# A change to a kernel

A Trainium2 kernel in raw Bass. Each change is traced through the code before it is run; then its result is given, and at the end why.

## The inputs

From the reference program:

~~~python
D_MODEL = 2048
BATCH = 1
SEQ = 256
DEPTH = 2
S5_WIDTH = D_MODEL // 2
S5_GROUP = 16
S5_GROUPS = S5_WIDTH // S5_GROUP
S5_STATE = 64
DA_HEADS = 8
DA_HEAD_DIM = 64
DA_V_DIM = 2 * DA_HEAD_DIM
DA_WIDTH = DA_HEADS * DA_V_DIM
E_IN = 2 * S5_WIDTH + 4 * DA_WIDTH
E_OUT = S5_WIDTH + DA_WIDTH
FOX_HEADS = 16
FOX_HEAD_DIM = D_MODEL // FOX_HEADS
FOX_WIDTH = FOX_HEADS * FOX_HEAD_DIM
O_IN = 4 * FOX_WIDTH + FOX_HEADS
Q_BLOCK = 128
N_EVEN = (DEPTH + 1) // 2
N_ODD = DEPTH // 2
EPS = 1e-6
kernel_name = "hybrid_s5_diffattn_fox_block"
~~~

The reference program's inputs, by name, type and shape:

~~~text
x: float32 [1, 256, 2048]
e_norm: float32 [1, 2048]
e_w_in: float32 [1, 2048, 6144]
e_w_out: float32 [1, 2048, 2048]
s5_lambda_re: float32 [1, 64, 64]
s5_lambda_im: float32 [1, 64, 64]
s5_log_dt: float32 [1, 64]
s5_b_re: float32 [1, 64, 64, 16]
s5_b_im: float32 [1, 64, 64, 16]
s5_c_re: float32 [1, 64, 16, 64]
s5_c_im: float32 [1, 64, 16, 64]
s5_d: float32 [1, 1024]
s5_w_glu: float32 [1, 1024, 1024]
s5_b_glu: float32 [1, 1024]
da_q_norm: float32 [1, 128]
da_k_norm: float32 [1, 128]
da_lambda_q1: float32 [1, 64]
da_lambda_k1: float32 [1, 64]
da_lambda_q2: float32 [1, 64]
da_lambda_k2: float32 [1, 64]
da_out_norm: float32 [1, 128]
o_norm: float32 [1, 2048]
o_w_in: float32 [1, 2048, 8208]
o_b_f: float32 [1, 16]
o_w_out: float32 [1, 2048, 2048]
fox_q_norm: float32 [1, 128]
fox_k_norm: float32 [1, 128]
~~~

## The kernel

This version passes the check below. Parts that the changes do not touch are left out, as marked.

~~~python
from contextlib import ExitStack
import math
import numpy as np
import concourse.bass as bass
from concourse import mybir
F32 = mybir.dt.float32
F32R = mybir.dt.float32r
I32 = mybir.dt.int32
ALU = mybir.AluOpType
ACT = mybir.ActivationFunctionType
AX = mybir.AxisListType
P = 128
T = 256
NT = T // P
D = 2048
KT = D // P
CW = 512
UK = 2
UNITS = KT // UK
RING = 4
LEAD = 3
S5W = 1024
CT = S5W // P
GP = 32
GPI = 8
DA_PAIRS = 4
FOX_PAIRS = 8
HD = 128
EPS = 1e-6
FAR = 1e30
MAGIC = 1.5 * 2.0 ** 23
TWO_PI = 2.0 * math.pi
PI_A = 6.28125
PI_B = float(np.float32(round((TWO_PI - PI_A) * 2.0 ** 17) / 2.0 ** 17))
PI_C = float(np.float32(TWO_PI - PI_A - PI_B))
SIN_SCALE = 6.283185
CH_S5 = 0
CH_DA = CH_S5 + 4
CH_GLU = CH_DA + 2 * DA_PAIRS
CH_OUT0 = CH_GLU + 1
CH_FOX = CH_OUT0 + D // CW
CH_OUT1 = CH_FOX + 2 * FOX_PAIRS
CH_END = CH_OUT1 + D // CW
FREE_DA = 2
FREE_FOX = FREE_DA + DA_PAIRS
FREE_OUT1 = FREE_FOX + FOX_PAIRS
SCR, CON = 13192, 2246
LAMBDA_INIT = 0.8 - 0.6 * math.exp(-0.3 * 0)
DA_LINKS, FOX_LINKS, DA_POOL_LINKS, FOX_POOL_LINKS = 29, 6, 20, 2
MAT_UNIT = 18
X_SLOT = [2 * g for g in range(GPI)]
Y_SLOT = [2 * g + 5 for g in range(GPI)]
QKT_SLOT = [1, 2]
SC_SLOT = {0: [3, 4, 5, 6], 1: [3, 5]}
EXP_SLOT = {0: [5, 5, 6, 7], 1: [4, 6]}
PT_SLOT = [7, 9]
PV_SLOT = [8, 11]
YT_SLOT = [12, 14]
WITH_GLU = {0: (1, 2), 1: (3,), 2: (4,), 3: (5, 6), 4: (7, 8), 5: (9,), 6: (10,), 7: (11,)}
AFTER_GLU = {0: (12, 13), 1: (14,)}
WITH_OUT1 = {0: (1, 2), 1: (3, 4), 2: (5, 6), 3: (7, 8), 4: (9, 10), 5: (11, 12), 6: (13, 14)}
OUT0_KT = (8, 10, 12, 0, 2, 4, 6, 14)
class Count:
    def __init__(self, sem):
        self.sem, self.base, self.local, self.it, self.per = sem, 0, 0, None, 0
    def enter(self, it, per):
        self.it, self.per, self.local = it, per, 0
    def leave(self, trips):
        assert self.local == self.per, (self.local, self.per)
        self.base += self.per * trips
        self.it, self.local = None, 0
    def inc(self, ins):
        ins.then_inc(self.sem, 1)
        if self.it is None:
            self.base += 1
        else:
            self.local += 1
        return ins
    def value(self):
        return self.base if self.it is None else self.it * self.per + (self.base + self.local)
def build(nc, d, out_dram):
    ctx = ExitStack()
    with ctx:
        def sb(name, shape, dt=F32):
            return ctx.enter_context(nc.sbuf_tensor(name, shape, dt))
        def sem(name):
            return ctx.enter_context(nc.semaphore(name))
        raw = sb("raw", [P, RING, UK * CW])
        wh = sb("wh", [P, RING, UK * CW], F32R)
        wl = sb("wl", [P, RING, UK * CW], F32R)
        xh = sb("xh", [P, KT, T], F32R)
        xl = sb("xl", [P, KT, T], F32R)
        yh = sb("yh", [P, KT, T], F32R)
        yl = sb("yl", [P, KT, T], F32R)
        res = sb("res", [P, NT, D])
        uz = sb("uz", [P, KT, T])
        scr = sb("scr", [P, SCR])
        con = sb("con", [P, CON])
        used = {"scr": 0, "con": 0}
        def carve(name, *shape, parts=P):
            buf = scr if name == "scr" else con
            n = int(np.prod(shape))
            at = used[name]
            used[name] += n
            assert used[name] <= (SCR if name == "scr" else CON), (name, used[name])
            v = buf[0:parts, at:at + n]
            if len(shape) == 2:
                v = v.rearrange("p (a b) -> p a b", a=shape[0])
            if len(shape) == 3:
                v = v.rearrange("p (a b c) -> p a b c", a=shape[0], b=shape[1])
            return v
        ident = carve("con", P)
        ones = carve("con", P)
        upto = carve("con", P)
        dist = carve("con", 3 * P)
        mask = carve("con", 3 * P)
        steps = carve("con", T)
        rbc = carve("con", T)
        colp = carve("con", 53)
        lamv = carve("con", 4, 64)
        small = carve("con", 256)
        e_col, o_col, d_col, bg_col = colp[:, 0:16], colp[:, 16:32], colp[:, 32:40], colp[:, 40:48]
        g_qk = (colp[:, 48:50], colp[:, 50:52])
        g_dao = colp[:, 52:53]
        def small_at(a, n):
            return small[:, a:a + n]
        ssq = small_at(0, 2)
        r_tok = small_at(2, 2)
        expo = small_at(4, 16)
        par = small_at(20, 2)
        nlam = small_at(22, 1)
        lt = small_at(23, 4)
        slope = small_at(27, 2)
        bf = small_at(29, 16)
        ss1 = small_at(45, 8).rearrange("p (t n) -> p t n", t=2)
        nmax = small_at(53, 8)
        lsum = small_at(61, 8)
        rec = small_at(69, 8)
        sso = small_at(77, 4)
        rno = small_at(81, 4)
        ssn = small_at(85, 16)
        rnn = small_at(101, 16)
        cq = small_at(117, 4)
        mag_st = small_at(121, GPI)
        r2_tok = small_at(145, 2)
        junk1 = small_at(160, 5)
        pint = small_at(150, 1)
        ssr = small_at(152, 2)
        half_pi = small_at(154, 1)
        magic, eps = small_at(155, 1), small_at(156, 2)
# ... lines 151 to 184 left out
        ldt_in = carve("scr", 2, parts=GP)
        b_n = carve("scr", 2, GP, 16)
        c_n = carve("scr", 2, CT, 64)
        bt = [carve("scr", GP, 16) for _ in range(4)]
        bd = carve("scr", 2, GP, 32)
# ... lines 190 to 203 left out
        bank = [ctx.enter_context(nc.psum_tensor(f"bank{i}", [P, CW], F32)) for i in range(8)]
# ... lines 205 to 211 left out
        x_in = [sem(f"x_in{k}") for k in range(4)]
        rows_in, par_in, bc_in, s5_in, wf_in, res_in = (sem(n) for n in
            ("rows_in", "par_in", "bc_in", "s5_in", "wf_in", "res_in"))
        out_done = sem("out_done")
        pool_const, tile_ps, tile_hi, tile_lo = (sem(n) for n in
# ... lines 217 to 243 left out
        def head_no(layer, a, h):
            return 2 * a + h + (2 * DA_PAIRS if layer else 0)
        def score_no(layer, a, k):
            return (4 * DA_PAIRS + 2 * a if layer else 4 * a) + k
        def place(eng, at):
            return at if isinstance(at, int) else eng.snap(at)
        def unit_rows(w, kt0, n=UK):
            return w.rearrange("(k p) n -> p k n", p=P)[:, kt0:kt0 + n, :]
        block = ctx.enter_context(nc.Block())
        @block.sync
        def _(sp):
            def load(c, j, src):
                dst = raw[:, j % RING, :]
                if len(src.shape) == 3:
                    sp.dma_start(dst.rearrange("p (k n) -> p k n", k=src.shape[1]), src).then_inc(raw_in[j % RING], 32)
                else:
                    dst = dst.rearrange("p (k b n) -> p k b n", k=UK, b=2)
                    for k in range(UK):
                        sp.dma_start(dst[:, k, :, :], src[:, k, :, :]).then_inc(raw_in[j % RING], 16)
            def chunk(c, cols, rot_kt=0):
                for j in range(UNITS):
                    src = cols(j)
                    if isinstance(c, int):
                        if UNITS * c + j >= RING:
                            sp.wait_ge(lo_done, UNITS * c + j - RING + 1)
                    load(c, j, src)
            w_e, w_eo, w_o, w_oo, w_g = d["e_w_in"][0], d["e_w_out"][0], d["o_w_in"][0], d["o_w_out"][0], d["s5_w_glu"][0]
            def s5_cols(j):
                if c == 0 and j < 4:
                    q = slice(j * CW, (j + 1) * CW)
                    sp.dma_start(res[:, :, q], d["x"][0].rearrange("(t p) n -> p t n", p=P)[:, :, q]).then_inc(x_in[j], 16)
                return unit_rows(w_e, UK * j)[:, :, CW * c:CW * (c + 1)]
            for c in range(4):
                chunk(CH_S5 + c, s5_cols)
            def pair_cols(w, base, width, j, at):
                v = unit_rows(w, UK * j)[:, :, base:base + 2 * width]
                return v.rearrange("p k (b s) -> p k b s", b=2)[:, :, :, bass.ds(at, 2 * HD)]
            def steps_of(w, base, width, ch, trips):
                for c in (0, 1):
                    chunk(ch + c, lambda j: pair_cols(w, base + 2 * width * c, width, j, 0))
                with sp.Fori(1, trips) as i:
                    at = sp.snap(i * (2 * HD))
                    for c in (0, 1):
                        for j in range(UNITS):
                            need = sp.snap(i * (2 * UNITS) + (UNITS * (ch + c) + j - RING + 1))
                            sp.wait_ge(lo_done, need)
                            load(None, j, pair_cols(w, base + 2 * width * c, width, j, at))
# ... lines 291 to 302 left out
        def _(pe):
            def unit_ready(c, j):
                pe.wait_ge(lo_done, (c * UNITS) + (j + 1))
# ... lines 306 to 335 left out
            def chunk_start(pair, free):
                pe.wait_ge(acc_free[pair], free + 1)
# ... lines 338 to 370 left out
            def p_turn(layer, a, h):
                n = head_no(layer, a, h)
                pe.wait_ge(p_ready, n + 1)
                if h == 0:
                    pe.wait_ge(qkt_sb, head_no(layer, a, 1) + 1)
                else:
                    pe.wait_ge(pt_sb, n)
                for b in range(3):
                    mm = nc.tensor.transpose(trb[:, b * P:(b + 1) * P],
                                             s_sb[:, 2 * h, b * P:(b + 1) * P], ident)
                mm.then_inc(pt_ps, 1)
# ... lines 382 to 394 left out
            def y_turn(layer, a, h):
                n = head_no(layer, a, h)
                pe.wait_ge(y_ready, n + 2)
                if h == 0:
                    pe.wait_ge(pt_sb, head_no(layer, a, 1) + 1)
                else:
                    pe.wait_ge(yt_lo, n + 1)
                for t in range(NT):
                    mm = nc.tensor.transpose(trb[:, t * P:(t + 1) * P], y_o[:, h, t, :], ident)
                mm.then_inc(yt_ps, 1)
# ... lines 405 to 418 left out
            def s5_in_x(i, j):
                c, q = j // 4, j % 4
                if j == 0:
                    pe.wait_ge(staged, i + 1)
                if not (isinstance(i, int) and i == 0 and j == 0):
                    pe.wait_ge(x_read, i * GPI + j)
                for r in range(2):
                    mm = nc.tensor.matmul(xb[:, r * T:(r + 1) * T], lb_st[32 * q:32 * q + 32, c, r, :],
                                          u_st[32 * q:32 * q + 32, c, :], start=True, stop=True)
                mm.then_inc(x_ps, 1)
            def s5_out_y(i, j):
                c, q = j // 4, j % 4
                pe.wait_ge(h_done, i * GPI + (j + 1))
                if j == 0:
                    pe.wait_ge(staged_c, i + 1)
                if j == 0 and not (isinstance(i, int) and i == 0):
                    pe.wait_ge(y_read, i)
                for r in range(2):
                    mm = nc.tensor.matmul(yb[32 * q:32 * q + 32, c * T:(c + 1) * T],
                                          cd_st[:, r, c, 32 * q:32 * q + 32], hs[j % 4][:, r, :],
                                          start=r == 0, stop=r == 1)
                mm.then_inc(y_ps, 1)
# ... lines 441 to 443 left out
            def tiles(b):
                if b % 2 == 0:
                    pe.wait_ge(x_in[b // 2], 16)
                if b >= 2:
                    pe.wait_ge(tile_lo, 2 * (b - 1))
                for e in range(2):
                    for t in range(NT):
                        kt = 2 * b + e
                        mm = nc.tensor.transpose(bank[4 + b % 2][:, e * T + t * P:e * T + (t + 1) * P],
                                                 res[:, t, kt * P:(kt + 1) * P], ident)
                mm.then_inc(tile_ps, 1)
            def parameters():
                pe.wait_ge(par_in, 16 * 12)
                pe.wait_ge(prm_ld, 1)
                nc.tensor.transpose(xb[:, 64:96], lamr_r, ident[0:GP, 0:GP])
                nc.tensor.transpose(xb[:, 96:128], lami_r, ident[0:GP, 0:GP])
                nc.tensor.transpose(xb[:, 160:197], rows, ident[0:37, 0:37])
                pe.wait_ge(prm_rows, 1)
                nc.tensor.transpose(xb[:, 128:160], ldt_r.rearrange("p a b -> p (a b)"), ident[0:GP, 0:GP])\
                    .then_inc(prm_ps, 1)
            def s5_matrix(m):
                if m >= 2:
                    pe.wait_ge(mat_sb, m - 1)
                if m == 0:
                    pe.wait_ge(bd_done, 1)
                if m == 8:
                    pe.wait_ge(cb_done, 2)
                for r in range(2):
                    src = bd[:, r, 4 * m:4 * m + 4, :].rearrange("p a b -> p (a b)") if m < 8 else (cb, cb2)[r][:, m - 8, :]
                    mm = nc.tensor.transpose(bank[4 + m % 2][:, r * P:(r + 1) * P], src, ident)
                mm.then_inc(mat_ps, 1)
            for b in range(LEAD):
                tiles(b)
            for c in range(4):
                chunk_start(c % 2, c // 2)
                for j in range(UNITS):
# ... lines 480 to 487 left out
                    if c == 1 and j == 1:
                        parameters()
                    if 0 <= c * UNITS + j - MAT_UNIT < 8:
                        s5_matrix(2 * (c * UNITS + j - MAT_UNIT))
                        s5_matrix(2 * (c * UNITS + j - MAT_UNIT) + 1)
            def step(layer, i, ch, use, first, side=None):
                for c in range(2):
# ... lines 495 to 540 left out
                    pe.wait_ge(glu_sig, 4 * n + 4)
                else:
                    pe.wait_ge(x1_done, 2 * (n - 1))
                for j in range(UNITS):
                    if n == 0 and j == 0:
                        pe.wait_ge(yt_lo, 2 * DA_PAIRS - 1)
                    if n == 0 and j == UNITS - 1:
                        pe.wait_ge(yt_lo, 2 * DA_PAIRS + 1)
                    if n == 0 and 3 <= j < UNITS - 1:
                        pe.wait_ge(glu_lo, OUT0_KT[j] + UK)
                    kt = OUT0_KT[j]
                    rows_unit(CH_OUT0 + n, j, (yh, yl), (kt, kt + 1), n % 2)
                    if n == 0:
                        for s in AFTER_GLU.get(j, ()):
                            attention(0, DA_PAIRS - 1, s)
                    if n and j == 2:
                        x1_turn(n - 1)
            def fox_gates():
                pe.wait_ge(wf_lo, 1)
                for kt in range(KT):
                    for x, first, last in ((xh, kt == 0, False), (xl, False, kt == KT - 1)):
                        mm = nc.tensor.matmul(yb[0:32, 0:T], wf2[:, kt, :], x[:, kt, :], start=first, stop=last)
                mm.then_inc(f_ps, 1)
            def fox_turn():
                pe.wait_ge(f_sbuf, 1)
                for t in range(NT):
                    mm = nc.tensor.transpose(yb[:, 400 + 32 * t:432 + 32 * t], f_sb[:, t * P:(t + 1) * P], ident[0:32, 0:32])
                mm.then_inc(f_tps, 1)
            def fox_sums():
                pe.wait_ge(f_ls, 1)
                nc.tensor.matmul(yb[:, 64:80], upto, ls[:, 0, :], start=True, stop=True)
                nc.tensor.matmul(yb[:, 80:96], ones, ls[:, 0, :], start=True, stop=False)
                nc.tensor.matmul(yb[:, 80:96], upto, ls[:, 1, :], start=False, stop=True)
                nc.tensor.matmul(yb[0:16, 128:256], ls[:, 0, :], upto, start=True, stop=True)
                nc.tensor.matmul(yb[0:16, 256:384], ls[:, 0, :], ones, start=True, stop=False)
                nc.tensor.matmul(yb[0:16, 256:384], ls[:, 1, :], upto, start=False, stop=True)\
                    .then_inc(c_ps, 1)
            def side(s):
                if s == 0:
                    x1_turn(3)
                if s == 5:
                    pe.wait_ge(x1_lo, KT)
                if s == 8:
                    fox_gates()
                if s == 9:
                    fox_turn()
                if s == 13:
                    fox_sums()
            pe.wait_ge(x1_lo, 12)
            def fox_first():
                for c in range(2):
                    pe.wait_ge(x1_done, 6 + 2 * c)
                    for j in range(UNITS):
                        s = c * UNITS + j
                        if s == 6:
                            pe.wait_ge(x1_lo, KT)
                        rows_unit(CH_FOX + c, j, (xh, xl), (UK * j, UK * j + 1), c)
                        side(s)
            fox_first()
            with pe.Fori(1, FOX_PAIRS) as i:
                step(1, i, CH_FOX, FREE_FOX, False)
            for n in range(4):
                if n < 2:
                    chunk_start(n, FREE_OUT1)
                else:
                    pe.wait_ge(x1_done, 8 + 2 * (n - 1))
                for j in range(UNITS):
                    if n == 0 and j == 0:
                        pe.wait_ge(yt_lo, 2 * (DA_PAIRS + FOX_PAIRS) - 1)
                    if n == 0 and j == UNITS - 1:
                        pe.wait_ge(yt_lo, 2 * (DA_PAIRS + FOX_PAIRS) + 1)
                    rows_unit(CH_OUT1 + n, j, (yh, yl), (UK * j, UK * j + 1), n % 2)
                    if n == 0:
                        for s in WITH_OUT1.get(j, ()):
                            attention(1, FOX_PAIRS - 1, s)
        def split_hi(act, c, j):
            if j >= UNITS:
                c, j = c + 1, j - UNITS
            act.wait_ge(raw_in[j % RING], c * 64 + (32 * (j // RING) + 32))
            act.wait_ge(unit_used, c * UNITS + (j - RING + 2)) if not (isinstance(c, int) and c * UNITS + j < RING) else None
            nc.scalar.activation(wh[:, j % RING, :], raw[:, j % RING, :], ACT.Copy).then_inc(hi_done, 1)
        def split_lo(dve, c, j):
            if j >= UNITS:
                c, j = c + 1, j - UNITS
            dve.wait_ge(hi_done, c * UNITS + (j + 1))
            nc.vector.tensor_tensor(wl[:, j % RING, :], raw[:, j % RING, :],
                                    wh[:, j % RING, :].bitcast(F32), ALU.subtract).then_inc(lo_done, 1)
        @block.scalar
        def _(act):
            link = act_link.inc
            def bc(src, n):
                return src.rearrange("(a n) -> a n", a=1).to_broadcast([P, n])
            act.dma_start(rows_e, d["e_norm"][0].rearrange("(a n) -> a n", n=P)).then_inc(rows_in, 16)
            small = [(rows[at:at + n, :], d[name][0].rearrange("(a n) -> a n", n=P), par_in) for at, name, n in
                     ((0, "o_norm", 16), (16, "s5_d", 8), (24, "s5_b_glu", 8), (32, "da_q_norm", 1),
                      (33, "da_k_norm", 1), (34, "fox_q_norm", 1), (35, "fox_k_norm", 1), (36, "da_out_norm", 1))]
            small += [(lamr_r, d["s5_lambda_re"][0].rearrange("(a b) p -> a (b p)", b=2), par_in),
                      (lami_r, d["s5_lambda_im"][0].rearrange("(a b) p -> a (b p)", b=2), par_in),
                      (ldt_in, d["s5_log_dt"][0].rearrange("(a b) -> a b", b=2), par_in),
                      (bf, bc(d["o_b_f"][0], 16), par_in)]
            small += [(b_n[:, at, :, :], d[name][0].rearrange("(a b) p h -> (b p) a h", b=2), s5_in)
                      for at, name in ((0, "s5_b_re"), (1, "s5_b_im"))]
            small += [(lamv[:, k, :], bc(d[name][0], 64), bc_in) for k, name in
                      enumerate(("da_lambda_q1", "da_lambda_k1", "da_lambda_q2", "da_lambda_k2"))]
            small += [(c_n[:, at, :, :], d[name][0].rearrange("(a b) h p -> (b h) a p", b=8), s5_in)
                      for at, name in ((0, "s5_c_re"), (1, "s5_c_im"))]
            def tiles_up(b):
                act.wait_ge(tile_ps, b + 1)
                for e in range(2):
                    kt = 2 * b + e
                    nc.scalar.activation(xh[:, kt, :], bank[4 + b % 2][:, e * T:(e + 1) * T],
                                         ACT.Copy, scale=e_col[:, kt:kt + 1]).then_inc(tile_hi, 1)
            def squares(t):
                nc.scalar.activation(junk, res[:, t, :], ACT.Square, accum_out=ssq[:, t:t + 1]).then_inc(ssq_done, 1)
                act.wait_ge(ssq_done, t + 1)
            act.wait_ge(prm_ps, 1)
            nc.scalar.activation(e_col, xb[:, 0:16], ACT.Copy).then_inc(prm_ld, 1)
            act.wait_ge(prm_ld, 1)
            for j in range(LEAD):
                tiles_up(j)
                split_hi(act, 0, j)
            def phases(n, j):
                if isinstance(n, int) and n == 0:
                    act.wait_ge(prm_ang, 3)
                    act.wait_ge(pool_const, 2)
                if not (isinstance(n, int) and n < 2):
                    act.wait_ge(tab_done, n * 2 - 2)
                at, w = place(act, n), ang[j % 2]
                nc.scalar.activation(w, steps, ACT.Identity, scale=phc[:, 3, bass.ds(at, 1)], bias=magic)
                nc.scalar.activation(ph[j % 2], steps, ACT.Copy, scale=phc[:, 0, bass.ds(at, 1)]).then_inc(phase_up, 1)
            def params(c, j):
                if (c, j) == (1, 2):
                    act.wait_ge(prm_ps, 2)
                    nc.scalar.activation(colp[:, 16:53], xb[:, 160:197], ACT.Copy).then_inc(prm_ld, 1)
                if (c, j) == (1, 4):
                    act.wait_ge(prm_ang, 1)
                    nc.scalar.activation(prm[3], prm[2], ACT.Exp).then_inc(prm_exp, 1)
                if (c, j) == (1, 5):
                    act.wait_ge(prm_ang, 2)
                    nc.scalar.activation(mag_all, prm[4], ACT.Exp).then_inc(prm_exp, 1)
                    act.wait_ge(lambda_done, 1)
                    nc.scalar.activation(lt[:, 2:4], lt[:, 0:2], ACT.Exp).then_inc(prm_exp, 1)
                    act.wait_ge(prm_ang, 3)
                    nc.scalar.activation(prm[11], prm[10], ACT.Sin, scale=SIN_SCALE).then_inc(prm_trig, 1)
                    nc.scalar.activation(prm[13], prm[10], ACT.Abs).then_inc(prm_trig, 1)
                    act.wait_ge(prm_trig, 2)
                    nc.scalar.activation(prm[12], prm[13], ACT.Sin, scale=-SIN_SCALE, bias=half_pi).then_inc(prm_trig, 1)
                if 0 <= c * UNITS + j - MAT_UNIT < 8:
                    for m in range(2 * (c * UNITS + j - MAT_UNIT), 2 * (c * UNITS + j - MAT_UNIT) + 2):
                        act.wait_ge(mat_ps, m + 1)
                        o = bank[4 + m % 2][:, 0:2 * P].rearrange("p (r s) -> p r s", r=2)
                        dst = lb[:, m, :, :] if m < 8 else cd[:, :, m - 8, :]
                        nc.scalar.activation(dst, o, ACT.Copy).then_inc(mat_sb, 1)
            for c in range(4):
                for j in range(UNITS):
                    if c == 0 and j + LEAD < UNITS:
                        tiles_up(j + LEAD)
                    split_hi(act, c, j + LEAD)
                    if c == 0:
                        for dst, src, arrived in small[3 * j:3 * j + 3]:
                            act.dma_start(dst, src).then_inc(arrived, 16)
                        if 4 <= j < 4 + NT:
                            squares(j - 4)
                    params(c, j)
                    if (c, j) in ((3, 3), (3, 5)):
                        phases((j - 3) // 2, (j - 3) // 2)
            def gate(s):
                if s == 7:
                    act.wait_ge(acc_free[1], FREE_DA + 1)
                    nc.scalar.activation(uz[:, CT:2 * CT, :], uz[:, CT:2 * CT, :], ACT.Silu).then_inc(silu_done, 1)
            def stage_mag(i):
                if isinstance(i, int) and i == 0:
                    act.wait_ge(prm_exp, 2)
                else:
                    act.wait_ge(scan_done, i * GPI)
                nc.scalar.activation(mag_st, phc[:, 2, bass.ds(place(act, i * GPI), GPI)], ACT.Copy).then_inc(staged_mag, 1)
            def stage_c(i):
                if isinstance(i, int) and i == 0:
                    act.wait_ge(mat_sb, 16)
                else:
                    act.wait_ge(y_ps, i * GPI)
                nc.scalar.activation(cd_st, cd[:, :, bass.ds(place(act, i * 2), 2), :], ACT.Copy).then_inc(staged_c, 1)
            def table(n, j):
                act.wait_ge(ang_done, n + 1)
                if not (isinstance(n, int) and n < 2):
                    act.wait_ge(h_done, n - 1)
                a = ang[j % 2]
                nc.scalar.activation(tab[j % 2][:, 1, :], a, ACT.Sin, scale=SIN_SCALE).then_inc(tab_done, 1)
                link(nc.scalar.activation(a, a, ACT.Abs))
                act.wait_ge(act_link.sem, act_link.value())
                nc.scalar.activation(tab[j % 2][:, 0, :], a, ACT.Sin, scale=-SIN_SCALE, bias=half_pi).then_inc(tab_done, 1)
            def gelus(i):
                act.wait_ge(y_read, i + 1)
                for c in (1, 0):
                    at = uz[:, bass.ds(place(act, i * 2 + c), 1), :].rearrange("p a t -> p (a t)")
                    nc.scalar.activation(at, at, ACT.Gelu_apprx_tanh).then_inc(gelu_done, 1)
                for k, c in enumerate((1, 0)):
                    act.wait_ge(gelu_done, i * 2 + (k + 1))
                    at = bass.ds(place(act, i * 2 + c), 1)
                    nc.scalar.activation(yh[:, at, :], uz[:, at, :], ACT.Copy).then_inc(s5_hi, 1)
            def qk_out(layer, i):
                r = r2_tok if layer else r_tok
                na = DA_PAIRS if layer else 0
                act.wait_ge(unit_used, i * (2 * UNITS) + (UNITS * ((CH_FOX if layer else CH_DA) + 1) + 1))
                if layer and isinstance(i, int):
                    act.wait_ge(r2_done, 1)
                if not (isinstance(i, int) and i == 0 and layer == 0):
                    act.wait_ge(qkt_ps, i * 2 + 2 * na)
                nc.scalar.activation(qk[:, 0, :], acc[0][0][:, :], ACT.Copy, scale=r[:, 0:1])
                nc.scalar.activation(qk[:, 1, :], acc[0][1][:, :], ACT.Copy, scale=r[:, 1:2]).then_inc(acc_free[0], 1)
            def qk_square(layer, i, t):
                na = DA_PAIRS if layer else 0
                first = isinstance(i, int) and i == 0
                act.wait_ge(acc_free[0], i + ((FREE_FOX if layer else FREE_DA) + 2))
                if t or layer or not first:
                    act.wait_ge(qk_ss, i * NT + (NT * na + t))
                if t == 0 and (layer == 0) != first:
                    act.wait_ge(p_ready, (2 * DA_PAIRS if layer else i * 2))
                nc.scalar.activation(s_sb[:, 1:4:2, 0:T], qk[:, t, :].rearrange("p (a b) -> p a b", a=2), ACT.Square)\
                    .then_inc(qk_sq, 1)
            def vz_out(layer, i):
                r = r2_tok if layer else r_tok
                na = DA_PAIRS if layer else 0
                act.wait_ge(unit_used, i * (2 * UNITS) + (UNITS * ((CH_FOX if layer else CH_DA) + 2) + 1))
                if not (isinstance(i, int) and i == 0 and layer == 0):
                    act.wait_ge(y_ready, i * 2 + (2 * na + 1))
                for t in range(NT):
                    nc.scalar.activation(vz[:, t, T:2 * T], acc[1][t][:, T:2 * T], ACT.Silu, scale=r[:, t:t + 1])
                for t in range(NT):
                    ins = nc.scalar.activation(vz[:, t, 0:T], acc[1][t][:, 0:T], ACT.Copy, scale=r[:, t:t + 1])
                ins.then_inc(acc_free[1], 1)
            def qkt_out(layer, a, h):
                act.wait_ge(qkt_ps, head_no(layer, a, h) + 1)
                for b in range(2):
                    ins = nc.scalar.activation(qkt[:, h, b, :], trb[:, b * T:(b + 1) * T], ACT.Copy,
                                               scale=g_qk[layer][:, b:b + 1])
                ins.then_inc(qkt_sb, 1)
            def exps(layer, a, k):
                s = k if layer == 0 else 2 * k
                act.wait_ge(sc_max, score_no(layer, a, k) + 1)
                for t, o, w in ((0, T, P), (1, 0, T)):
                    ins = nc.scalar.activation(s_sb[:, s, o:o + w], s_sb[:, s, o:o + w], ACT.Exp,
                                               bias=nmax[:, 2 * s + t:2 * s + t + 1],
                                               accum_out=lsum[:, 2 * s + t:2 * s + t + 1])
                ins.then_inc(p_exp if layer == 0 else p_ready, 1)
            def pt_out(layer, a, h):
                n = head_no(layer, a, h)
                act.wait_ge(pt_ps, n + 1)
                nc.scalar.activation(p_t[:, h, :], trb[:, 0:3 * P], ACT.Copy).then_inc(pt_sb, 1)
            def out_squares(a, h):
                act.wait_ge(pv_ps, head_no(0, a, h) + 1)
                for t in range(NT):
                    ins = nc.scalar.activation(y_o[:, h, t, :], scb[:, t * P:(t + 1) * P], ACT.Square, scale=HD ** -0.5,
                                               accum_out=sso[:, 2 * h + t:2 * h + t + 1])
                ins.then_inc(pv_ssq, 1)
            def yt_out(layer, a, h):
                n = head_no(layer, a, h)
                act.wait_ge(yt_ps, n + 1)
                kt = place(act, 2 * a + h + (8 if layer == 0 else 0))
                nc.scalar.activation(yh[:, bass.ds(kt, 1), :], trb[:, 0:T].rearrange("p (a t) -> p a t", a=1), ACT.Copy,
                                     scale=g_dao if layer == 0 else 1.0).then_inc(yt_hi, 1)
            def fox_cols(a, h):
                n = 2 * a + h
                if h == 0:
                    act.wait_ge(sc_max, score_no(1, a, 0))
                    act.wait_ge(c_done, 2)
                nc.scalar.activation(cq[:, 2 * h:2 * h + 2].rearrange("p (a b) -> p a b", b=1),
                                     c_sb[:, :, bass.ds(place(act, n), 1)], ACT.Copy).then_inc(fox_cq, 1)
# ... lines 809 to 868 left out
            def glu_up(n):
                act.wait_ge(glu_y, n + 1)
                nc.scalar.activation(yh[:, n, :], uz[:, n, :], ACT.Copy).then_inc(glu_hi, 1)
# ... lines 872 to 875 left out
            def x1_up(n):
                for e in range(4):
                    kt = 4 * n + e
                    if e % 2 == 0:
                        act.wait_ge(x1_ps, 2 * n + e // 2 + 1)
                    nc.scalar.activation(xh[:, kt, :], bank[4 + 2 * (n % 2) + e // 2][:, e % 2 * T:(e % 2 + 1) * T],
                                         ACT.Copy, scale=o_col[:, kt:kt + 1]).then_inc(x1_hi, 1)
            def x1_keep(n):
                for t in range(NT):
                    act.wait_ge(x1_done, 2 * n + t + 1)
                    if n or t:
                        act.wait_ge(x1_ssq, 2 * n + t)
                    nc.scalar.activation(qk[:, 1, :], x1_st[n % 2][:, t, :], ACT.Square,
                                         accum_out=ss1[:, t, n:n + 1]).then_inc(x1_ssq, 1)
# ... lines 890 to 939 left out
        def _(dve):
            def link(ins):
                dve_link.inc(ins)
                dve.wait_ge(dve_link.sem, dve_link.value())
# ... lines 944 to 950 left out
            def tiles_low(b):
                dve.wait_ge(tile_hi, 2 * b + 2)
                for e in range(2):
                    kt = 2 * b + e
                    v.scalar_tensor_tensor(out=xl[:, kt, :], in0=bank[4 + b % 2][:, e * T:(e + 1) * T],
                                           scalar=e_col[:, kt:kt + 1], in1=xh[:, kt, :].bitcast(F32),
                                           op0=ALU.mult, op1=ALU.subtract).then_inc(tile_lo, 1)
# ... lines 958 to 960 left out
            def diagonal():
                dve.wait_ge(r_done, 1)
                dve.wait_ge(pool_const, 1)
                for t in range(NT):
                    ins = v.tensor_scalar(rbc[:, t * P:(t + 1) * P], ident, r_tok[:, t:t + 1], None, ALU.mult)
                ins.then_inc(diag_done, 1)
            def rbc_out():
                dve.wait_ge(rbc_ps, 1)
                v.tensor_copy(rbc, yb[:, 0:T]).then_inc(rbc_done, 1)
            lr, li, ldt, dt, lrdt, th, n, a, b, _, turn, sn, cs, ab, den, t1, t2, kr, ki, nr = prm
            def angles_ready():
                dve.wait_ge(prm_ld, 2)
                v.tensor_copy(lr, xb[:, 64:96])
                v.tensor_copy(li, xb[:, 96:128])
                v.tensor_copy(ldt, xb[:, 128:160]).then_inc(prm_ang, 1)
            def turns():
                dve.wait_ge(prm_ang, 1)
                dve.wait_ge(prm_exp, 1)
                link(v.memset(phc[:, :, GP:GP + 2], 0.0))
                v.tensor_tensor(lrdt, lr, dt, ALU.mult).then_inc(prm_ang, 1)
                link(v.tensor_tensor(th, li, dt, ALU.mult))
                link(v.tensor_scalar(n, th, 1.0 / TWO_PI, MAGIC, ALU.mult, ALU.add))
                link(v.tensor_scalar(n, n, -MAGIC, None, ALU.add))
                link(v.scalar_tensor_tensor(out=a, in0=n, scalar=-PI_A, in1=th, op0=ALU.mult, op1=ALU.add))
                link(v.scalar_tensor_tensor(out=a, in0=n, scalar=-PI_B, in1=a, op0=ALU.mult, op1=ALU.add))
                link(v.tensor_scalar(phr[:, :], a, 1.0 / TWO_PI, None, ALU.mult))
                link(v.tensor_copy(ph_hi, phr[:, :].bitcast(F32)))
                link(v.scalar_tensor_tensor(out=b, in0=ph_hi, scalar=-PI_A, in1=a, op0=ALU.mult, op1=ALU.add))
                link(v.scalar_tensor_tensor(out=b, in0=ph_hi, scalar=-PI_B, in1=b, op0=ALU.mult, op1=ALU.add))
                link(v.tensor_tensor(n, n, ph_hi, ALU.add))
                link(v.scalar_tensor_tensor(out=b, in0=n, scalar=-PI_C, in1=b, op0=ALU.mult, op1=ALU.add))
                link(v.tensor_scalar(ph_lo, b, 1.0 / TWO_PI, None, ALU.mult))
                link(v.tensor_tensor(turn, ph_hi, ph_lo, ALU.add))
                v.tensor_copy(ph_all, turn).then_inc(prm_ang, 1)
            def b_factors():
                link(v.tensor_tensor(t1, lr, lr, ALU.mult))
                link(v.tensor_tensor(t2, li, li, ALU.mult))
                link(v.tensor_tensor(den, t1, t2, ALU.add))
                link(v.reciprocal(den, den))
                dve.wait_ge(prm_exp, 2)
                dve.wait_ge(prm_trig, 3)
                mag = mag_all
                link(v.tensor_tensor(nr, mag, cs, ALU.mult))
                link(v.tensor_scalar(nr, nr, -1.0, None, ALU.add))
                link(v.tensor_tensor(sn, mag, sn, ALU.mult))
                link(v.tensor_tensor(t1, nr, lr, ALU.mult))
                link(v.tensor_tensor(t2, sn, li, ALU.mult))
                link(v.tensor_tensor(kr, t1, t2, ALU.add))
                link(v.tensor_tensor(kr, kr, den, ALU.mult))
                link(v.tensor_tensor(t1, sn, lr, ALU.mult))
                link(v.tensor_tensor(t2, nr, li, ALU.mult))
                link(v.tensor_tensor(ki, t1, t2, ALU.subtract))
                link(v.tensor_tensor(ki, ki, den, ALU.mult))
                v.memset(bd, 0.0).then_inc(prm_done, 1)
            def b_blocks():
                dve.wait_ge(s5_in, 16 * 4)
                def wide(x):
                    return x.rearrange("p (a b) -> p a b", b=1).to_broadcast([P, GP, 16])
                br, bi = b_n[:, 0, :, :], b_n[:, 1, :, :]
                v.tensor_tensor(bt[0], br, wide(kr), ALU.mult)
                v.tensor_tensor(bt[1], bi, wide(ki), ALU.mult)
                v.tensor_tensor(bt[2], bi, wide(kr), ALU.mult)
                link(v.tensor_tensor(bt[3], br, wide(ki), ALU.mult))
                dve.wait_ge(prm_done, 1)
                for g in range(2):
                    rows_ = slice(64 * g, 64 * g + 64)
                    for r, op in ((0, ALU.subtract), (1, ALU.add)):
                        ins = v.tensor_tensor(bd[rows_, r, :, 16 * g:16 * g + 16], bt[2 * r][rows_], bt[2 * r + 1][rows_], op)
                ins.then_inc(bd_done, 1)
            def c_blocks():
                dve.wait_ge(pool_const, 2)
                link(v.tensor_scalar(pint.bitcast(I32), pint.bitcast(I32), 16, None, ALU.bitwise_and))
                link(v.tensor_copy(par[:, 1:2], pint.bitcast(I32)))
                link(v.tensor_scalar(par[:, 1:2], par[:, 1:2], 1.0 / 16, None, ALU.mult))
                link(v.tensor_scalar(par[:, 0:1], par[:, 1:2], -1.0, 1.0, ALU.mult, ALU.add))
                for r, dst, sign in ((0, cb, 1.0), (1, cb2, -1.0)):
                    for g in range(2):
                        ins = v.tensor_scalar(dst[:, :, 64 * g:64 * g + 64], c_n[:, r, :, :], par[:, g:g + 1],
                                              sign, ALU.mult, ALU.mult)
                    ins.then_inc(cb_done, 1)
            def gains():
                dve.wait_ge(bc_in, 16 * 4)
                dve.wait_ge(prm_ld, 2)
                v.tensor_scalar(g_qk[0][:, 0:1], g_qk[0][:, 0:1], 64 ** -0.5, None, ALU.mult)
                v.tensor_scalar(g_qk[1][:, 0:1], g_qk[1][:, 0:1], float(HD) ** -0.5, None, ALU.mult)
                v.tensor_scalar(g_dao, g_dao, 1.0 - LAMBDA_INIT, None, ALU.mult).then_inc(slopes, 1)
                link(v.tensor_tensor(lamv[:, 0:4:2, :], lamv[:, 0:4:2, :], lamv[:, 1:4:2, :], ALU.mult))
                v.tensor_reduce(lt[:, 0:2], lamv[:, 0:4:2, :], AX.X, ALU.add).then_inc(lambda_done, 1)
                for h in range(2):
                    ins = v.memset(slope[:, h:h + 1], -(2.0 ** -(h + 1)))
                link(ins)
            def lam_end():
                dve.wait_ge(prm_exp, 3)
                link(v.tensor_tensor(nlam, lt[:, 2:3], lt[:, 3:4], ALU.subtract))
                link(v.tensor_scalar(nlam, nlam, LAMBDA_INIT, None, ALU.add))
            def angles(n, j):
                w = ang[j % 2]
                dve.wait_ge(phase_up, n + 1)
                link(v.scalar_tensor_tensor(out=w, in0=w, scalar=-MAGIC, in1=ph[j % 2], op0=ALU.add, op1=ALU.subtract))
                link(v.scalar_tensor_tensor(out=w, in0=steps, scalar=phc[:, 1, bass.ds(n, 1)], in1=w,
                                            op0=ALU.mult, op1=ALU.subtract))
                v.tensor_scalar(w, w, 0.5, -0.5, ALU.min, ALU.max).then_inc(ang_done, 1)
            def log_steps():
                dve.wait_ge(par_in, 16 * 12)
                v.tensor_copy(ldt_r, ldt_in.rearrange("p (a b) -> p a b", b=1).to_broadcast([GP, 2, 64])).then_inc(prm_rows, 1)
            aside = {(0, 6): diagonal, (1, 0): log_steps, (1, 2): angles_ready, (1, 3): gains, (1, 4): turns,
                     (1, 5): b_factors, (1, 6): b_blocks, (2, 1): c_blocks, (2, 2): lam_end}
            for c in range(4):
                for j in range(UNITS):
                    if c == 0 and j + LEAD < UNITS:
                        tiles_low(j + LEAD)
                    split_lo(dve, c, j + LEAD)
                    if (c, j) in aside:
                        aside[c, j]()
                    if (c, j) in ((3, 4), (3, 6)):
                        angles((j - 4) // 2, (j - 4) // 2)
                if c == 0:
                    rbc_out()
                    dve.wait_ge(rbc_done, 1)
                dve.wait_ge(unit_used, UNITS * (c + 1) + 1)
                for half in range(2):
                    o = acc[c % 2][half][:, :].rearrange("p (a t) -> p a t", a=2)
                    ins = v.tensor_tensor(uz[:, 4 * c + 2 * half:4 * c + 2 * half + 2, :], o,
                                          rbc.rearrange("p (a t) -> p a t", a=1).to_broadcast([P, 2, T]), ALU.mult)
                ins.then_inc(acc_free[c % 2], 1)
            def stage(i):
                if isinstance(i, int) and i == 0:
                    dve.wait_ge(mat_sb, 16)
                else:
                    dve.wait_ge(x_ps, i * GPI)
                v.tensor_copy(lb_st, lb[:, bass.ds(i * 2, 2), :, :])
                v.tensor_copy(u_st, uz[:, bass.ds(i * 2, 2), :]).then_inc(staged, 1)
            def rotate_in(i, j):
                dve.wait_ge(x_ps, i * GPI + (j + 1))
                dve.wait_ge(tab_done, i * (2 * GPI) + 2 * (j + 1))
                if j >= 4 or not (isinstance(i, int) and i == 0):
                    dve.wait_ge(y_ps, i * GPI + (j - 3))
                if j >= 2 or not (isinstance(i, int) and i == 0):
                    dve.wait_ge(h_done, i * GPI + (j - 1))
                m1, (m2, _) = hs[j % 4], rot[j % 2]
                x = xb[:, :].rearrange("p (r t) -> p r t", r=2)
                c, s = (tab[j % 2][:, k:k + 1, :].to_broadcast([P, 2, T]) for k in range(2))
                v.tensor_tensor(m1, x, c, ALU.mult)
                v.tensor_tensor(m2, x, s, ALU.mult).then_inc(x_read, 1)
            def scan(i, j):
                dve.wait_ge(g_done, i * GPI + (j + 1))
                if j == 0:
                    dve.wait_ge(staged_mag, i + 1)
                m1, g = hs[j % 4], rot[j % 2][1]
                mag = mag_st[:, j:j + 1].to_broadcast([P, T])
                for r in range(2):
                    ins = v.tensor_tensor_scan(m1[:, r, :], mag, g[:, r, :], 0.0, ALU.mult, ALU.add)
                ins.then_inc(scan_done, 1)
            def s5_out(i):
                dve.wait_ge(y_ps, i * GPI + GPI)
                for c in range(2):
                    u = uz[:, bass.ds(i * 2 + c, 1), :].rearrange("p a t -> p (a t)")
                    ins = v.scalar_tensor_tensor(out=u, in0=u,
                                                 scalar=d_col[:, bass.ds(i * 2 + c, 1)],
                                                 in1=yb[:, c * T:(c + 1) * T], op0=ALU.mult, op1=ALU.add)
                ins.then_inc(y_read, 1)
            def s5_low(i):
                for k, c in enumerate((1, 0)):
                    dve.wait_ge(s5_hi, i * 2 + (k + 1))
                    at = bass.ds(i * 2 + c, 1)
                    v.tensor_tensor(yl[:, at, :], uz[:, at, :], yh[:, at, :].bitcast(F32), ALU.subtract).then_inc(s5_lo, 1)
            def qk_squares(layer, i, t):
                na = DA_PAIRS if layer else 0
                seg = 64 if layer == 0 else HD
                n = CW // seg
                dve.wait_ge(qk_sq, i * NT + (NT * na + t + 1))
                link(v.tensor_reduce(ssn[:, t * n:(t + 1) * n].rearrange("p (a s) -> p a s", a=2),
                                     s_sb[:, 1:4:2, 0:T].rearrange("p a (s e) -> p a s e", e=seg), AX.X, ALU.add))
                at = ssn[:, t * n:(t + 1) * n]
                v.tensor_scalar(at, at, 1.0 / seg, EPS, ALU.mult, ALU.add).then_inc(qk_ss, 1)
            def score_in(layer, a, k):
                h = k // 2 if layer == 0 else k
                s = k if layer == 0 else 2 * k
                dve.wait_ge(sc_ps, score_no(layer, a, k) + 1)
                if layer == 0:
                    link(v.scalar_tensor_tensor(out=s_sb[:, s, :], in0=dist, scalar=slope[:, h:h + 1],
                                                in1=scb[:, 0:3 * P], op0=ALU.mult, op1=ALU.add))
                else:
                    dve.wait_ge(fox_cq, 2 * a + (k + 1))
                    v.scalar_tensor_tensor(out=s_sb[:, s, 0:T], in0=mask[:, 0:T], scalar=cq[:, 2 * h + 1:2 * h + 2],
                                           in1=scb[:, 0:T], op0=ALU.add, op1=ALU.add)
                    link(v.scalar_tensor_tensor(out=s_sb[:, s, T:T + P], in0=mask[:, T:T + P], scalar=cq[:, 2 * h:2 * h + 1],
                                                in1=scb[:, T:T + P], op0=ALU.add, op1=ALU.add))
                v.tensor_reduce(nmax[:, 2 * s:2 * s + 1], s_sb[:, s, T:T + P], AX.X, ALU.max, negate=True)
                v.tensor_reduce(nmax[:, 2 * s + 1:2 * s + 2], s_sb[:, s, 0:T], AX.X, ALU.max, negate=True).then_inc(sc_max, 1)
            def combine(a, h):
                dve.wait_ge(p_exp, score_no(0, a, 2 * h + 1) + 1)
                k = 4 * h
                link(v.reciprocal(rec[:, k:k + 4], lsum[:, k:k + 4]))
                link(v.tensor_scalar(rec[:, k + 2:k + 4], rec[:, k + 2:k + 4], nlam, None, ALU.mult))
                for t, o, w in ((0, T, P), (1, 0, T)):
                    p1, p2 = s_sb[:, 2 * h, o:o + w], s_sb[:, 2 * h + 1, o:o + w]
                    ins = v.tensor_scalar(p2, p2, rec[:, k + 2 + t:k + 3 + t], None, ALU.mult)
                link(ins)
                for t, o, w in ((0, T, P), (1, 0, T)):
                    p1, p2 = s_sb[:, 2 * h, o:o + w], s_sb[:, 2 * h + 1, o:o + w]
                    ins = v.scalar_tensor_tensor(out=p1, in0=p1, scalar=rec[:, k + t:k + t + 1], in1=p2,
                                                 op0=ALU.mult, op1=ALU.subtract)
                ins.then_inc(p_ready, 1)
            def head_out(layer, a, h):
                n = head_no(layer, a, h)
                if layer == 0:
# ... lines 1168 to 1178 left out
            def yt_low(layer, a, h):
                n = head_no(layer, a, h)
                dve.wait_ge(yt_hi, n + 1)
                kt = bass.ds(2 * a + h + (8 if layer == 0 else 0), 1)
                v.scalar_tensor_tensor(out=yl[:, kt, :], in0=trb[:, 0:T].rearrange("p (a t) -> p a t", a=1),
                                       scalar=g_dao if layer == 0 else 1.0, in1=yh[:, kt, :].bitcast(F32),
                                       op0=ALU.mult, op1=ALU.subtract).then_inc(yt_lo, 1)
            def fox_keys(a, h):
                if h == 0:
                    dve.wait_ge(sc_ps, score_no(1, a, 0))
                    dve.wait_ge(c_split, 1)
                v.tensor_scalar(nck[:, h, :], nks, sel[:, bass.ds(2 * a + h, 1)], None, ALU.mult).then_inc(fox_b, 1)
# ... lines 1191 to 1247 left out
            def glu_mul(n):
                if n == 0:
                    dve.wait_ge(silu_done, 1)
                dve.wait_ge(glu_sig, n + 1)
                v.tensor_tensor(glu_s[:, n, :], glu_s[:, n, :], uz[:, CT + n, :], ALU.mult).then_inc(glu_y0, 1)
                dve.wait_ge(glu_y0, n + 1)
                v.tensor_tensor(uz[:, n, :], uz[:, n, :], glu_s[:, n, :], ALU.mult).then_inc(glu_y, 1)
            def glu_low(n):
                dve.wait_ge(glu_hi, n + 1)
                v.tensor_tensor(yl[:, n, :], uz[:, n, :], yh[:, n, :].bitcast(F32), ALU.subtract).then_inc(glu_lo, 1)
            def x1_low(n):
                for e in range(4):
                    kt = 4 * n + e
                    dve.wait_ge(x1_hi, 2 * (kt // 2) + 2)
                    v.scalar_tensor_tensor(out=xl[:, kt, :],
                                           in0=bank[4 + 2 * (n % 2) + e // 2][:, e % 2 * T:(e % 2 + 1) * T],
                                           scalar=o_col[:, kt:kt + 1], in1=xh[:, kt, :].bitcast(F32),
                                           op0=ALU.mult, op1=ALU.subtract).then_inc(x1_lo, 1)
# ... lines 1266 to 1344 left out
            def link(ins):
                pool_link.inc(ins)
                pool.wait_ge(pool_link.sem, pool_link.value())
# ... lines 1348 to 1369 left out
            def rotate_in(i, j):
                pool.wait_ge(x_read, i * GPI + (j + 1))
                m1, (m2, gg) = hs[j % 4], rot[j % 2]
                g.tensor_tensor(gg[:, 0, :], m1[:, 0, :], m2[:, 1, :], ALU.add)
                g.tensor_tensor(gg[:, 1, :], m1[:, 1, :], m2[:, 0, :], ALU.subtract).then_inc(g_done, 1)
            def rotate_out(i, j):
                pool.wait_ge(scan_done, i * GPI + (j + 1))
                m1, (m2, gg) = hs[j % 4], rot[j % 2]
                c, s = (tab[j % 2][:, k:k + 1, :].to_broadcast([P, 2, T]) for k in range(2))
                link(g.tensor_tensor(m2, m1, s, ALU.mult))
                link(g.tensor_tensor(gg, m1, c, ALU.mult))
                g.tensor_tensor(m1[:, 0, :], gg[:, 0, :], m2[:, 1, :], ALU.subtract)
                g.tensor_tensor(m1[:, 1, :], gg[:, 1, :], m2[:, 0, :], ALU.add).then_inc(h_done, 1)
            def qk_norm(layer, i, t):
                na = DA_PAIRS if layer else 0
                seg = 64 if layer == 0 else HD
                n = CW // seg
                pool.wait_ge(qk_ss, i * NT + (NT * na + t + 1))
                at = slice(t * n, (t + 1) * n)
                link(g.tensor_tensor(rnn[:, at], ssn[:, at], expo[:, at], ALU.pow))
                x = qk[:, t, :].rearrange("p (s e) -> p s e", e=seg)
                rn = rnn[:, t * n:(t + 1) * n].rearrange("p (s e) -> p s e", e=1)
                g.tensor_tensor(x, x, rn.to_broadcast([P, n, seg]), ALU.mult).then_inc(qk_ready, 1)
            def out_norm(a, h):
                pool.wait_ge(pv_ssq, head_no(0, a, h) + 1)
                link(g.tensor_tensor(sso[:, 2 * h:2 * h + 2], sso[:, 2 * h:2 * h + 2], eps, ALU.add))
                g.tensor_tensor(rno[:, 2 * h:2 * h + 2], sso[:, 2 * h:2 * h + 2], expo[:, 0:2], ALU.pow).then_inc(pv_rn, 1)
# ... lines 1397 to 1430 left out
_INS = ["x", "e_norm", "e_w_in", "e_w_out", "s5_lambda_re", "s5_lambda_im", "s5_log_dt", "s5_b_re", "s5_b_im",
# ... lines 1432 to 1434 left out
def kernel(**inputs):
# ... lines 1436 to 1441 left out
    for name in _INS:
        a = _np.ascontiguousarray(inputs[name])
        arrays[f"in_{name}"] = a
        args[name] = nc.dram_tensor(f"in_{name}", a.shape, _mybir.dt.from_np(a.dtype), kind="ExternalInput").ap()
    out = nc.dram_tensor("out_dram", (1, T, D), F32, kind="ExternalOutput").ap()
# ... lines 1447 to 1450 left out
~~~

## The check

Each version is built for the chip and then run in the instruction-level simulator with its race detector on. The run must end, and the outputs must be finite and agree with the reference within bounds. A version can fail by a data race, a semaphore race, a deadlock, NaN or inf, wrong values, a read of memory that it has not written, or a refusal by the build. The simulator fills memory that was never written with NaN and refuses most reads of bytes that still belong to an earlier tile.

## Change 1, to the kernel above

~~~diff
--- before.py
+++ after.py
@@ -47,7 +47,7 @@
 SCR, CON = 13192, 2246
 LAMBDA_INIT = 0.8 - 0.6 * math.exp(-0.3 * 0)
 DA_LINKS, FOX_LINKS, DA_POOL_LINKS, FOX_POOL_LINKS = 29, 6, 20, 2
-MAT_UNIT = 18
+MAT_UNIT = 23
 X_SLOT = [2 * g for g in range(GPI)]
 Y_SLOT = [2 * g + 5 for g in range(GPI)]
 QKT_SLOT = [1, 2]
@@ -638,11 +638,11 @@
                       (lami_r, d["s5_lambda_im"][0].rearrange("(a b) p -> a (b p)", b=2), par_in),
                       (ldt_in, d["s5_log_dt"][0].rearrange("(a b) -> a b", b=2), par_in),
                       (bf, bc(d["o_b_f"][0], 16), par_in)]
-            small += [(b_n[:, at, :, :], d[name][0].rearrange("(a b) p h -> (b p) a h", b=2), s5_in)
+            matrices = [(b_n[:, at, :, :], d[name][0].rearrange("(a b) p h -> (b p) a h", b=2), s5_in)
                       for at, name in ((0, "s5_b_re"), (1, "s5_b_im"))]
             small += [(lamv[:, k, :], bc(d[name][0], 64), bc_in) for k, name in
                       enumerate(("da_lambda_q1", "da_lambda_k1", "da_lambda_q2", "da_lambda_k2"))]
-            small += [(c_n[:, at, :, :], d[name][0].rearrange("(a b) h p -> (b h) a p", b=8), s5_in)
+            matrices += [(c_n[:, at, :, :], d[name][0].rearrange("(a b) h p -> (b h) a p", b=8), s5_in)
                       for at, name in ((0, "s5_c_re"), (1, "s5_c_im"))]
             def tiles_up(b):
                 act.wait_ge(tile_ps, b + 1)
@@ -697,8 +697,11 @@
                         tiles_up(j + LEAD)
                     split_hi(act, c, j + LEAD)
                     if c == 0:
-                        for dst, src, arrived in small[3 * j:3 * j + 3]:
+                        for dst, src, arrived in small[2 * j:2 * j + 2]:
                             act.dma_start(dst, src).then_inc(arrived, 16)
+                    if c == 1 and j % 2 == 0:
+                        dst, src, arrived = matrices[j // 2]
+                        act.dma_start(dst, src).then_inc(arrived, 16)
                         if 4 <= j < 4 + NT:
                             squares(j - 4)
                     params(c, j)
@@ -1064,7 +1067,7 @@
                 dve.wait_ge(par_in, 16 * 12)
                 v.tensor_copy(ldt_r, ldt_in.rearrange("p (a b) -> p a b", b=1).to_broadcast([GP, 2, 64])).then_inc(prm_rows, 1)
             aside = {(0, 6): diagonal, (1, 0): log_steps, (1, 2): angles_ready, (1, 3): gains, (1, 4): turns,
-                     (1, 5): b_factors, (1, 6): b_blocks, (2, 1): c_blocks, (2, 2): lam_end}
+                     (1, 5): b_factors, (2, 2): lam_end, (2, 3): b_blocks, (2, 6): c_blocks}
             for c in range(4):
                 for j in range(UNITS):
                     if c == 0 and j + LEAD < UNITS:
~~~

### Trace

1. Hunks in the diff's order.
 - `MAT_UNIT` goes from 18 to 23. It gates `s5_matrix` on PE and the `mat_ps` wait with the copy into `lb` or `cd` on ScalarE. Banks 4 and 5, `mat_ps` and `mat_sb` are touched.
 - The `b_n` and `c_n` loads leave `small` and form a new list `matrices`, still on `s5_in`.
 - In the ScalarE chunk loop, `small` is sliced two per j instead of three. A new `if c == 1 and j % 2 == 0:` issues `matrices[j // 2]`. The unchanged lines `if 4 <= j < 4 + NT: squares(j - 4)` now follow at the indentation of that new block's body. `ssq`, `ssq_done` and `junk` are concerned.
 - On VectorE, `aside` moves `b_blocks` from (1,6) to (2,3) and `c_blocks` from (2,1) to (2,6). `lam_end` stays at (2,2).

2. Is every matrix turn still issued? The condition is `0 <= c * UNITS + j - MAT_UNIT < 8`. The first unit is 23, which is (2,7), giving m = 0 and 1. A middle one is unit 27, (3,3), giving m = 8 and 9. The last is unit 30, (3,6), giving m = 14 and 15. The final unit of the loop is 31, so all 16 turns run and `mat_sb` reaches 16, which is what `stage` and `stage_c` wait for.

3. Do the matrix inputs exist by then? PE at m = 0 waits `bd_done` 1. VectorE raises it in `b_blocks` at (2,3). At m = 8 PE waits `cb_done` 2, raised in `c_blocks` at (2,6). Both producers stand before the unit that needs them. `b_blocks` also waits `prm_done` 1, given by `b_factors` at (1,5). The ScalarE turn at (2,7) first does `split_hi` for unit 26, which waits `unit_used` 24, and then waits `mat_ps` 1. PE reaches that turn in unit 23, whose split was made three steps earlier. No cycle arises here.

4. Do the DMA counts still match? `small` now holds 8 + 4 + 4 = 16 entries. Slices `2j:2j+2` for j = 0 take entries 0 and 1, for j = 3 take 6 and 7, and for j = 7 take 14 and 15. All 16 are issued. `par_in` gets 8 + 4 = 12 completions, matching `16 * 12`. `bc_in` gets 4, matching `16 * 4`. `matrices` has four entries issued at j = 0, 2, 4, 6, so `s5_in` can reach 64, as `b_blocks` asks. `c_blocks` follows `b_blocks` on the same queue and inherits that full wait. Destinations and sources are the same expressions, so no operand rule changes.

5. Which trips now call `squares`? The enclosing test is `c == 1 and j % 2 == 0`.
 - c = 0: none, although (0,4) and (0,5) called it before.
 - c = 1, j = 0 and 2: `4 <= j` is false.
 - c = 1, j = 4: `squares(0)`.
 - c = 1, j = 5: odd, so the outer block is skipped.
 - c = 1, j = 6: `6 < 6` is false.
 - c = 2 and 3: none.
 
 So `squares(1)` is never issued. `ssq[:, 1:2]` gets no write from this function and `ssq_done` ends at 1 instead of 2. The one remaining call is also moved from unit 4 to unit 12.

6. Who needs the sums early? VectorE runs `diagonal` at (0,6): `dve.wait_ge(r_done, 1)`, then it multiplies `ident` by `r_tok[:, t:t + 1]` for both t. `r_tok` is the per-token scale and `ssq` holds the per-token sum of squares. The lines that turn `ssq` into `r_tok` and raise `r_done` are left out. Both `r_tok` columns are consumed, so that producer needs both `ssq` columns, and the only printed increments of `ssq_done` are in `squares`. A producer that waits for both columns waits for `ssq_done` 2, which never comes. One that waits only for 1 needs `squares(0)` at (1,4).

7. Could even the weaker wait be met? Suppose VectorE stops at (0,6).
 - Its `split_lo` calls have covered units 0 to 9, so `lo_done` is 10 at most.
 - `log_steps` at (1,0) is behind the stop, so `prm_rows` stays 0.
 - PE at (1,1) calls `parameters()`, whose last transpose follows `pe.wait_ge(prm_rows, 1)`. PE stops there and `prm_ps` stays at 1.
 - ScalarE at (1,2) runs `params(1, 2)`: `act.wait_ge(prm_ps, 2)`. It stops there.
 - `squares(0)` stands at (1,4), two trips later in the same stream.
 
 The cycle is: VectorE waits `r_done`, which waits for the squares. The squares are behind ScalarE's `prm_ps` wait. That waits for PE, which waits for `prm_rows`, which is behind VectorE's own stop. The Trainium skill's architecture overview says each engine has its own instruction stream and engines meet only through semaphores, and its PSUM page calls the ScalarE and VectorE queues strict FIFO. So nothing issues `squares(0)` around the blocked wait.

8. Does a second path block as well? Without the `prm_ps` wait, ScalarE at (1,4) would first do `split_hi` of unit 15, which waits `unit_used` 8 + (7 - 4 + 2) = 13. VectorE's `wait_ge(unit_used, UNITS * (c + 1) + 1)` shows the count runs one ahead of finished units, so 13 means 12 finished units. `lo_done` stands at 10, so PE cannot finish 12. This closes the same ring a second time.

9. Could a wrong value or NaN come first? That would need `r_done` to rise without the squares, reading `ssq` unwritten. The printed pair `ssq_done` and `r_done` exists to order those steps, and the version before the change had both sums at (0,4) and (0,5), ahead of `diagonal` at (0,6). No printed line supports an unguarded read, so it remains a small alternative.

10. Weighing. The retimed matrix turns and the split DMA list hold. The captured `squares` call is the fault: one call is lost, and the other lies behind a ring of waits through VectorE, PE and ScalarE. It is met in the first chunk on every schedule. The run is expected to stop with VectorE at `r_done`, PE at `prm_rows` and ScalarE at `prm_ps` 2.

Verdict before the run: it deadlocks (chance of passing: 2 in 100).

### Result

The version deadlocked.

~~~text
DeadlockException: Deadlock detected!
simulate(): machine quiescent with 41 timeline(s) still parked — deadlock:
  core 0 I-1079: parked on SemWait { wait: SyncWait { sync_type: semaphore, id: 126, ant_name: Some("diag_done"), wait_mode: sem_ge_imm, wait_value: Some(1), wait_reg: None }, receive_overhead_ns: 29 }
  core 0 I-1096: parked on Devic
~~~

## Trying a fix

Step 5 found the fault: `squares` was captured by the `c == 1` block. The message's `diag_done` wait for 1 needs `diagonal`'s final increment, which sits behind `r_done` at (0,6). I-1096's line is cut. Repair must restore both squares at (0,4) and (0,5).

~~~diff
--- before.py
+++ after.py
@@ -700,9 +700,9 @@
                         for dst, src, arrived in small[2 * j:2 * j + 2]:
                             act.dma_start(dst, src).then_inc(arrived, 16)
+                        if 4 <= j < 4 + NT:
+                            squares(j - 4)
                     if c == 1 and j % 2 == 0:
                         dst, src, arrived = matrices[j // 2]
                         act.dma_start(dst, src).then_inc(arrived, 16)
-                        if 4 <= j < 4 + NT:
-                            squares(j - 4)
                     params(c, j)
                     if (c, j) in ((3, 3), (3, 5)):
~~~

Both calls return to the first chunk, so `ssq_done` reaches 2 before `diagonal` at (0,6) and `diag_done` can rise. The matrix loads keep their four issues and 64 counts. The patch adds no count or space. The remaining risk is hidden by the first fault: matrix turns now run to unit 30, beside `phases` at (3,3) and (3,5). If left-out lines overlay `cb` or `bd` with `ang` or `ph`, a race would show. Chance of passing: 77 in 100.

The patched version passed the check.

The run confirms that the `squares` placement was the fault, and that the later matrix turns bring no second one to light. The patched version was not run on a chip. The patch cures the fault, with both sums issued at (0,4) and (0,5) again, and it adds no wait. It gives up no part of the change: `MAT_UNIT`, `matrices` and the new `aside` places all stay. The overlay named in the forecast was a guess at left-out lines, and no race showed.

## Why change 1 failed

The deciding rule comes from the code: each wait needs all the increments it counts to be issued, and none of them may stand behind a wait that, directly or through other engines, needs this one to pass first. Before the change, both squares lines stood under `if c == 0:`, so their increments came at j = 4 and 5 with no wait on anything behind `diagonal`.

A chip would be expected to hang too: the second `ssq_done` increment is in no instruction stream and the first is behind the ring of waits, and the Trainium skill's page on debugging hangs lists unsatisfiable semaphore waits as a cause.

The trace in hindsight. The verdict was right. Step 5 decided it, and step 6 tied the squares to `r_done`.

Step 10 is likely false in "PE at `prm_rows`": the message shows a wait on `diag_done`, and the likely waiter is PE, short of `parameters()`. Step 7's "PE stops there" and ScalarE's stop at `prm_ps` 2 rest on PE getting past that unprinted wait. The ring through VectorE's own stop holds either way.

Step 8 recounts correctly: 13 means 12 finished units against `lo_done` 10. It places the stop at least one trip late: at (1,3) the `split_hi` of unit 14 waits `unit_used` 12, which means 11 finished units, so ScalarE would not get to (1,4) at all. The prologue behind that 10 and the producer of `r_done` are left out. The result settles the doubt of step 9: the run stopped in a deadlock. The pass of the patched version bears out steps 2 to 4 for the retimed matrix turns and the split DMA list.

To carry over. When a block is inserted above an existing nested `if` in an unrolled multi-engine loop, list which (c, j) trips still reach the old body, then check that every increment that is waited for is still issued, and that no wait ahead of it in its own stream depends, directly or through other engines, on the wait that it releases.
